# A change to a kernel

A Trainium2 kernel in Tile for eight cores. Each change is traced through the code before it is run; then its result is given, and at the end why.

## The inputs

From the reference program:

~~~python
D_MODEL = 1024
BATCH = 1
SEQ = 2048
DEPTH = 2
DEC_BATCH = 1
DEC_SEQ = 512
PAST_LEN = 128
HEAD_DIM = 64
N_HEADS = D_MODEL // HEAD_DIM
N_KV_HEADS = N_HEADS // 4
GROUP = N_HEADS // N_KV_HEADS
ATTN_WIDTH = N_HEADS * HEAD_DIM
KV_WIDTH = N_KV_HEADS * HEAD_DIM
ATTN_IN_WIDTH = 2 * ATTN_WIDTH + 2 * KV_WIDTH
WINDOW = 128
BLOCK = 128
NUM_BUCKETS = 32
MAX_DISTANCE = 128
N_FGROUPS = 4
FGROUP_CH = D_MODEL // N_FGROUPS
FOURIER_WIDTH = D_MODEL
RMS_EPS = 1e-6
N_MIXERS = 2
N_ATTN_LAYERS = (DEPTH + 1) // 2
N_FOURIER_LAYERS = DEPTH // 2
kernel_name = "hybrid_window_gqa_fnet_encoder"
_drawn_inputs = setup_float32
def setup_float32(seed: int = 0) -> dict:
    key = jax.random.key(0)
    ks = jax.random.split(key, 12)
    f32 = jnp.float32
    return {
        "x_prompt": jax.random.normal(ks[0], (BATCH, SEQ, D_MODEL), f32),
        "x_sample": jax.random.normal(ks[1], (DEC_BATCH, DEC_SEQ, D_MODEL), f32),
        "rel_bias": 0.5 * jax.random.normal(ks[2], (NUM_BUCKETS, N_HEADS), f32),
        "attn_norm": 1.0 + 0.02 * jax.random.normal(ks[3], (N_ATTN_LAYERS, D_MODEL), f32),
        "attn_w_in": jax.random.normal(ks[4], (N_ATTN_LAYERS, D_MODEL, ATTN_IN_WIDTH), f32) * D_MODEL ** -0.5,
        "attn_w_out": jax.random.normal(ks[5], (N_ATTN_LAYERS, ATTN_WIDTH, D_MODEL), f32) * ATTN_WIDTH ** -0.5,
        "attn_sink": 0.5 * jax.random.normal(ks[6], (N_ATTN_LAYERS, N_HEADS), f32),
        "fourier_norm": 1.0 + 0.02 * jax.random.normal(ks[7], (N_FOURIER_LAYERS, D_MODEL), f32),
        "fourier_w_gate": jax.random.normal(ks[8], (N_FOURIER_LAYERS, D_MODEL, FOURIER_WIDTH), f32) * D_MODEL ** -0.5,
        "fourier_w_out": jax.random.normal(ks[9], (N_FOURIER_LAYERS, FOURIER_WIDTH, D_MODEL), f32) * FOURIER_WIDTH ** -0.5,
        "final_norm": 1.0 + 0.02 * jax.random.normal(ks[10], (D_MODEL,), f32),
    }
def setup_float32(seed=0):
    import zlib
    import numpy as np
    out = dict(_drawn_inputs(seed))
    spreads = {}
    factors = {'attn_norm': 8.0, 'attn_sink': 8.0, 'fourier_norm': 36.032, 'final_norm': 8.532}
    for name, (base, spread) in spreads.items():
        noise = np.random.default_rng([zlib.crc32(name.encode()), seed]).standard_normal(out[name].shape)
        drawn = base * np.exp(spread * noise) if base else spread * noise
        out[name] = __import__('jax').numpy.asarray(drawn.astype(out[name].dtype))
    for name, factor in factors.items():
        out[name] = (out[name] * factor).astype(out[name].dtype)
    return out
def setup_inputs():
    return {k: jnp.asarray(v).astype(jnp.bfloat16) for k, v in setup_float32(0).items()}
~~~

## The kernel

This version passes the check below.

~~~python
import functools
import math
from contextlib import ExitStack
import ml_dtypes
import numpy as np
from concourse import bass, mybir
from concourse.kernels.custom_comms.operand import DstId, remote_transfer
from concourse.libnrt import (
    TRN2_NUM_CORES_PER_NODE,
    PhysicalAddress,
    get_dma_mask_from_physical,
    logical_to_physical_core_id,
)
AF = mybir.ActivationFunctionType
ALU = mybir.AluOpType
BF = mybir.dt.bfloat16
F16 = mybir.dt.float16
F32 = mybir.dt.float32
GROUP = [list(range(8))]
BIG = 1e30
def input_shard_spec():
    rows = (None, ("core_a", "core_b", "hbm"), None)
    return {"x_prompt": rows, "x_sample": rows}
@functools.cache
def _physical(node_parity):
    return tuple(logical_to_physical_core_id(lg, node_parity, trn_type="TRN2") for lg in range(TRN2_NUM_CORES_PER_NODE))
@functools.cache
def _route(node_parity, phys, to_rank_of):
    table = _physical(node_parity)
    logical = table.index(phys)
    rank = logical % 8
    dst = table[logical - rank + to_rank_of % 8]
    pa = PhysicalAddress.from_phys(dst)
    return DstId(rid=pa.rid, pnc=pa.pnc), get_dma_mask_from_physical(phys, dst)
def _rank(node_parity, phys):
    return _physical(node_parity).index(phys) % 8
def _some(mask, n, turn):
    bits = [e for e in range(16) if mask >> e & 1]
    bits = bits[-n:] if turn % 2 else bits[:n]
    return sum(1 << e for e in bits)
def _bucket(rel):
    half = 16
    n = -rel
    ret = (n < 0).astype(np.int32) * half
    n = np.abs(n)
    max_exact = half // 2
    large = max_exact + (
        np.log(np.maximum(n, 1) / max_exact) / math.log(128 / max_exact) * (half - max_exact)
    ).astype(np.int32)
    large = np.minimum(large, half - 1)
    return ret + np.where(n < max_exact, n, large)
def _constants():
    c = {}
    rel = np.arange(512) - 127 - 128
    hot = np.zeros((33, 512))
    inside = np.abs(rel) <= 128
    bucket = _bucket(rel)
    hot[bucket[inside], np.nonzero(inside)[0]] = -1.0
    hot[32, ~inside] = BIG
    c["hot"] = hot.astype(ml_dtypes.bfloat16)
    tab = np.zeros((8, 322))
    tab[0, 320] = BIG
    tab[7, 321] = BIG
    for r in range(8):
        pos = 64 * (r - 2) + np.arange(320)
        tab[r, :320][(pos < 0) | (pos >= 512)] = BIG
    c["tab"] = tab.astype(ml_dtypes.bfloat16)
    c["idn"] = np.eye(128).astype(np.float16)
    eye = np.eye(128)
    c["flip"] = (0.5 * np.stack([eye[::-1], np.kron(np.eye(2), np.eye(64)[::-1])], 1)).astype(ml_dtypes.bfloat16)
    ch = np.arange(256)[:, None]
    w = []
    for lo in (0, 64):
        k = np.arange(lo, lo + 65)[None, :]
        w += [np.cos(2 * np.pi * ch * k / 256) * 2, np.sin(2 * np.pi * ch * k / 256) * 2]
    w = np.concatenate(w, 1).reshape(2, 128, 260).transpose(1, 0, 2)
    c["cdft"] = np.ascontiguousarray(w).astype(np.float16)
    def seq(S, parts, nrt):
        r = np.arange(S // 4)[:, None]
        m = np.arange(S // 4)[None, :]
        out = []
        for n1 in range(4):
            th = 2 * np.pi * ((r * (4 * m + n1)) % S) / S
            out += [np.cos(th), -np.sin(th)]
        a = np.stack(out) / math.sqrt(S)
        a = a.reshape(4, 2, nrt, parts, S // 4).transpose(3, 0, 1, 2, 4)
        return np.ascontiguousarray(a).astype(np.float16)
    c["sdp"] = seq(2048, 128, 4)
    c["sds"] = seq(512, 64, 2)
    return c
def kernel(tc, ins, outs):
    nc = tc.nc
    C = {k: nc.inline_tensor(v, name="c_" + k) for k, v in _constants().items()}
    win = ins["attn_w_in"][0].rearrange("(kt p) n -> p kt n", p=128)
    TT = [(0, 128), (1, 128), (2, 64)]
    with ExitStack() as ctx:
        enter = ctx.enter_context
        sb = enter(tc.tile_pool(name="sb", bufs=1))
        wk = enter(tc.tile_pool(name="wk", bufs=5))
        ps = enter(tc.tile_pool(name="ps", bufs=1, space=bass.MemoryType.PSUM))
        E = mybir.EngineType
        enter(tc.manual_schedule(engines={E.PE, E.Activation, E.DVE, E.SP, E.Pool}))
        c1 = ExitStack()
        l1 = c1.enter_context(tc.tile_pool(name="l1", bufs=1))
        NB = {"s": 3, "t": 2, "o": 1, "p": 2}
        rr = [0]
        def psum(shape, dt=F32, tag=None):
            if tag is None:
                tag = "sptsposp"[rr[0] % 8]
                rr[0] += 1
            return ps.tile(shape, dt, name="ps_" + tag, tag=tag, bufs=NB[tag])
        def w16(shape, name, dt=BF):
            return wk.tile(shape, dt, name=name, tag="w16")
        def evac(out, in_, eng):
            if eng == "v":
                nc.vector.tensor_copy(out, in_)
            elif eng == "g":
                nc.gpsimd.tensor_copy(out, in_)
            else:
                nc.scalar.copy(out, in_)
        xt = l1.tile([128, 3, 1024], BF, name="xt")
        xp = ins["x_prompt"][0].rearrange("(t p) d -> p t d", p=128)
        idf = sb.tile([128, 128], F16, name="idf")
        gin = l1.tile([8, 128], BF, name="gin")
        gin2 = l1.tile([8, 128], BF, name="gin2")
        wkv = l1.tile([128, 8, 512], BF, name="wkv")
        wrb = l1.tile([33, 16], BF, name="wrb")
        hot = l1.tile([33, 512], BF, name="hot")
        msk = l1.tile([128, 322], BF, name="msk")
        sink = l1.tile([128, 16], BF, name="sink")
        sinks = l1.tile([128, 8], BF, name="sinks")
        flip = l1.tile([128, 2, 128], BF, name="flip")
        cdft = sb.tile([128, 2, 260], F16, name="cdft")
        gfb = sb.tile([128, 1024], BF, name="gfb")
        wq = w16([128, 8, 1024], "wq")
        wg = w16([128, 8, 1024], "wg")
        nc.sync.dma_start(out=xt[:, 0], in_=xp[:, 0])
        nc.scalar.dma_start(out=gin[:], in_=ins["attn_norm"][0].rearrange("(k p) -> k p", p=128))
        nc.gpsimd.dma_start(out=idf[:], in_=C["idn"][:])
        nc.sync.dma_start(out=xt[:, 1], in_=xp[:, 1])
        nc.scalar.dma_start(out=wrb[0:32], in_=ins["rel_bias"][:, :])
        nc.scalar.dma_start(out=hot[:], in_=C["hot"][:])
        nc.sync.dma_start(out=xt[0:64, 2], in_=ins["x_sample"][0])
        nc.sync.dma_start(out=wkv[:, :, 256:512], in_=win[:, :, 1280:1536])
        nc.sync.dma_start(out=wkv[:, :, 0:256], in_=win[:, :, 1024:1280])
        nc.sync.dma_start(out=wq[:, :, 0:512], in_=win[:, :, 0:512])
        pid = nc.gpsimd.partition_id()
        warm = l1.tile([128, 512], BF, name="warm")
        nc.vector.memset(warm[:], 0.0)
        eps = sb.tile([128, 1], F32, name="eps")
        nc.vector.memset(eps[:], 1024e-6)
        one = sb.tile([128, 2], F32, name="one")
        nc.vector.memset(one[:], 1.0)
        def table(func):
            nc.scalar.activation(one[:, 1:2], one[:, 0:1], func)
        table(AF.Sqrt)
        ones = sb.tile([128, 128], BF, name="ones")
        nc.vector.memset(ones[:], 1.0)
        wp = psum([128, 512], tag="p")
        for _ in range(14):
            nc.tensor.matmul(wp[:], lhsT=warm[:, 0:128], rhs=warm[:], start=True, stop=True)
        kl = l1.tile([128, 2, 320], F16, name="kl")
        Vw = l1.tile([128, 4, 256], BF, name="Vw")
        Vs = l1.tile([128, 3, 256], BF, name="Vs")
        vl = l1.tile([128, 768], BF, name="vl")
        kTw = l1.tile([128, 2, 512], F16, name="kTw")
        kTs = l1.tile([128, 2, 5, 64], F16, name="kTs")
        shake = l1.tile([128, 2], F32, name="shake")
        cc_stack = ExitStack()
        cc = cc_stack.enter_context(tc.collective(
            replica_groups=GROUP, shared_outs=[kTw[:], kTs[:], Vw[:], Vs[:], shake[:]], sems=3))
        idb = sb.tile([128, 128], BF, name="idb")
        nc.vector.tensor_copy(idb[:], idf[:])
        nc.vector.memset(wrb[32:33], 1.0)
        gT = sb.tile([128, 16], F32, name="gT")
        gT32 = sb.tile([128, 8], F32, name="gT32")
        gp = psum([128, 16], BF, tag="p")
        nc.tensor.transpose(gp[:, 0:8], gin[:], idb[0:8, 0:8])
        nc.vector.tensor_scalar(gT32[:], gp[:, 0:8], 32.0, None, op0=ALU.mult)
        hT = l1.tile([128, 8, 320], F16, name="hT", tag="hT")
        ss = sb.tile([128, 3], F32, name="ss")
        inv = sb.tile([128, 3], F32, name="inv")
        lined = nc.dram_tensor("lined", [16, 512], BF)
        tps, h0s = [], []
        def normed(t, n):
            sqj = l1.tile([128, 1024], BF, name="sqj", bufs=1)
            h0 = l1.tile([128, 1024], F16, name="h0", bufs=2)
            nc.scalar.activation(sqj[0:n], xt[0:n, t], AF.Square, accum_out=ss[0:n, t:t + 1])
            nc.scalar.activation(inv[0:n, t:t + 1], ss[0:n, t:t + 1], AF.Sqrt, bias=eps[0:n])
            nc.vector.reciprocal(inv[0:n, t:t + 1], inv[0:n, t:t + 1])
            nc.vector.tensor_scalar(h0[0:n], xt[0:n, t], inv[0:n, t:t + 1], None, op0=ALU.mult)
            tp = psum([128, 8, 128], F16, tag="tpt"[t])
            for kt in range(8):
                nc.tensor.transpose(tp[:, kt, 0:n], h0[0:n, kt * 128:kt * 128 + 128], idf[0:n, 0:n])
            tps.append(tp)
        def scaled(t, n, vec):
            cols = slice(t * 128, t * 128 + n)
            nc.vector.tensor_tensor(hT[:, 0:vec, cols], tps[t][:, 0:vec, 0:n],
                                    gT32[:, 0:vec].unsqueeze(2).to_broadcast([128, vec, n]), op=ALU.mult)
            for kt in range(vec, 8):
                nc.scalar.activation(hT[:, kt, cols], tps[t][:, kt, 0:n], AF.Copy, scale=gT32[:, kt:kt + 1])
        lp = psum([16, 512], tag="s")
        nc.tensor.matmul(lp[:], lhsT=wrb[:], rhs=hot[:], start=True, stop=True)
        normed(0, 128)
        line = l1.tile([16, 512], BF, name="line")
        nc.vector.tensor_copy(line[:], lp[:])
        nc.sync.dma_start(out=lined[:], in_=line[:])
        normed(1, 128)
        scaled(0, 128, 8)
        normed(2, 64)
        scaled(1, 128, 4)
        scaled(2, 64, 8)
        table(AF.Exp)
        nc.gpsimd.dma_start(out=msk[:], in_=C["tab"][bass.ds(pid, 1), :].partition_broadcast(128))
        nc.gpsimd.dma_start(out=sink[:], in_=ins["attn_sink"][0:1, :].partition_broadcast(128))
        sk = ins["attn_sink"][0:1, :].rearrange("o (k x h) -> o k x h", k=2, x=2)
        for x in range(2):
            for k in range(2):
                nc.gpsimd.dma_start(out=sinks[x * 64:(x + 1) * 64, k * 4:k * 4 + 4],
                                    in_=sk[0:1, k, x, :].partition_broadcast(64))
        nc.gpsimd.dma_start(out=flip[:], in_=C["flip"][:])
        nc.gpsimd.dma_start(out=gin2[:], in_=ins["fourier_norm"][0].rearrange("(k p) -> k p", p=128))
        qz = l1.tile([128, 8, 128], F16, name="qz")
        nc.gpsimd.memset(qz[:], 0.0)
        tabp = l1.tile([128, 16, 5, 128], BF, name="tabp")
        def toep(h0, hn, j0, jn, qn):
            base = lined[h0:h0 + hn, :]
            return bass.AP(tensor=base.tensor, offset=base.offset + 128 - qn + j0, ap=[[1, qn], [512, hn], [1, jn]])
        for k in range(2):
            nc.sync.dma_start(out=tabp[:, k * 8:k * 8 + 8, 1:4].rearrange("p h c j -> p h (c j)"), in_=toep(k * 8, 8, 0, 384, 128))
        tabs = l1.tile([128, 8, 320], BF, name="tabs")
        moves = [
            {1: [z for k in range(2) for z in ((kl[:, k, 128:256], kTw[:, k, 0:128]), (kl[:, k, 256:320], kTs[:, k, 1]))],
             -1: [z for k in range(2) for z in ((kl[:, k, 0:128], kTw[:, k, 384:512]), (kl[:, k, 256:320], kTs[:, k, 3]))],
             2: [(kl[:, k, 256:320], kTs[:, k, 0]) for k in range(2)],
             -2: [(kl[:, k, 256:320], kTs[:, k, 4]) for k in range(2)]},
            {1: [(vl[:, 256:512], Vw[:, 0]), (vl[0:64, 512:768], Vs[64:128, 0])],
             -1: [(vl[:, 0:256], Vw[:, 3]), (vl[0:64, 512:768], Vs[64:128, 1])],
             2: [(vl[0:64, 512:768], Vs[0:64, 0])],
             -2: [(vl[0:64, 512:768], Vs[0:64, 2])]},
        ]
        def project_v(t, n, tag, eng):
            p = psum([128, 256], tag=tag)
            for kt in range(8):
                nc.tensor.matmul(p[0:n], lhsT=hT[:, kt, t * 128:t * 128 + n], rhs=wkv[:, kt, 256:512],
                                 start=kt == 0, stop=kt == 7)
            evac(vl[0:n, t * 256:t * 256 + 256], p[0:n], eng)
        project_v(0, 128, "s", "s")
        project_v(1, 128, "s", "s")
        for kp in range(2):
            p = psum([128, 320], tag="so"[kp])
            for kt in range(8):
                nc.tensor.matmul(p[:], lhsT=wkv[:, kt, kp * 128:kp * 128 + 128], rhs=hT[:, kt, :],
                                 start=kt == 0, stop=kt == 7)
            evac(kl[:, kp], p[:], "sv"[kp])
        project_v(2, 64, "t", "s")
        for arm in tc.SwitchCoreId([E.Pool], n=512):
            par, phys = arm.node_id_4 & 1, arm.pa.phys
            me = _rank(par, phys)
            routes = {d: _route(par, phys, me + d) for d in (1, -1, 2, -2)}
            masks, taken = {}, 0
            for d in sorted(routes, key=lambda d: bin(routes[d][1]).count("1")):
                masks[d] = _some(routes[d][1] & ~taken, 4, 0)
                taken |= masks[d]
            for kind in range(2):
                sends = []
                for d, pieces in moves[kind].items():
                    to = routes[d][0]
                    sends.append(bass.RemoteDMATransfer(
                        dma_engine_mask=masks[d],
                        pieces=[([src], [bass.Dst(dst, rid=to.rid, pnc=to.pnc, write_sem=cc.sems[kind].sem)])
                                for src, dst in pieces]))
                cc.remote_dma_fused(sends)
        nc.gpsimd.memset(wq[0:1, 0, 512:513], 0.0)
        cc.wait_inc(cc.sems[0], 16, acquire=[kTw[:], kTs[:]])
        cc.wait_inc(cc.sems[1], 16, acquire=[Vw[:], Vs[:]])
        passed = cc.remote_sem_update_broadcast(cc.sems[2]).ins
        nc.sync.dma_start(out=wq[:, :, 512:1024], in_=win[:, :, 512:1024])
        nc.sync.dma_start(out=wg[:, :, 0:512], in_=win[:, :, 1536:2048])
        for x in range(2):
            for k in range(2):
                nc.sync.dma_start(out=tabs[x * 64:x * 64 + 64, k * 4:k * 4 + 4], in_=toep(k * 8 + x * 4, 4, 0, 320, 64))
        nc.sync.dma_start(out=wg[:, :, 512:1024], in_=win[:, :, 2048:2560])
        wo = w16([128, 8, 1024], "wo")
        nc.sync.dma_start(out=wo[:], in_=ins["attn_w_out"][0].rearrange("(kt p) n -> p kt n", p=128))
        nsk = l1.tile([128, 16], F32, name="nsk")
        nc.vector.tensor_scalar(nsk[:], sink[:], -1.0, None, op0=ALU.mult)
        nsks = l1.tile([128, 8], F32, name="nsks")
        nc.vector.tensor_scalar(nsks[:], sinks[:], -1.0, None, op0=ALU.mult)
        edge = l1.tile([128, 2], F32, name="edge")
        nc.gpsimd.tensor_copy(Vw[:, 1:3].rearrange("p b n -> p (b n)"), vl[:, 0:512])
        nc.gpsimd.tensor_copy(kTs[:, :, 2], kl[:, :, 256:320])
        nc.gpsimd.tensor_copy(Vs[0:64, 1], vl[0:64, 512:768])
        def finish_tables():
            nc.vector.tensor_copy(edge[:], msk[:, 320:322])
            for k in range(2):
                tb = tabp[:, k * 8:k * 8 + 8]
                nc.vector.tensor_copy(tb[:, :, 0], tb[:, :, 1])
                nc.vector.tensor_scalar(tb[:, :, 1], tb[:, :, 1], edge[:, 0:1], None, op0=ALU.add)
                nc.vector.tensor_scalar(tb[:, :, 4], tb[:, :, 3], edge[:, 1:2], None, op0=ALU.add)
        sg = l1.tile([128, 8, 320], BF, name="sg")
        def project_gate(i):
            p = psum([128, 320], tag="p")
            for kt in range(8):
                nc.tensor.matmul(p[:], lhsT=wg[:, kt, i * 128:i * 128 + 128], rhs=hT[:, kt, :],
                                 start=kt == 0, stop=kt == 7)
            def act():
                th = l1.tile([128, 320], BF, name="th", bufs=2)
                nc.scalar.activation(th[:], p[:], AF.Tanh, scale=0.5)
                return lambda: nc.vector.scalar_tensor_tensor(sg[:, i], th[:], 1.0, p[:], op0=ALU.add, op1=ALU.mult)
            return act
        qT = l1.tile([128, 8, 256], F16, name="qT")
        def project_q(i):
            kp, h = i // 4, i % 4
            p = psum([128, 320], tag="p")
            for kt in range(8):
                for x in range(2):
                    hd = kp * 8 + x * 4 + h
                    nc.tensor.matmul(p[x * 64:x * 64 + 64], lhsT=wq[:, kt, hd * 64:hd * 64 + 64], rhs=hT[:, kt, :],
                                     start=kt == 0, stop=kt == 7)
            def act():
                nc.scalar.activation(qT[:, i, :].rearrange("p (b q) -> p b q", b=2),
                                     p[:, 0:256].rearrange("p (b q) -> p b q", b=2)[:, :, ::-1], AF.Copy, scale=-0.125)
                def vec():
                    for x in range(2):
                        nc.vector.tensor_scalar(qz[x * 64:x * 64 + 64, i, x * 64:x * 64 + 64],
                                                p[x * 64:x * 64 + 64, 256:320][:, ::-1], -0.125, None, op0=ALU.mult)
                return vec
            return act
        og_box = []
        class Group:
            pass
        def score(g, k):
            p = psum([128, 384], tag="s")
            g.pr.append(p)
            if g.b < 2:
                i, x = g.kp * 4 + 2 * g.hh + k // 2, k % 2
                rows = slice(x * 64, x * 64 + 64)
                nc.tensor.matmul(p[:], lhsT=qT[rows, i, g.b * 128:g.b * 128 + 128],
                                 rhs=kTw[rows, g.kp, g.b * 128:g.b * 128 + 384], start=True, stop=True)
            else:
                nc.tensor.matmul(p[:, 0:320], lhsT=qz[:, g.kp * 4 + k],
                                 rhs=kTs[:, g.kp].rearrange("p c k -> p (c k)"), start=True, stop=True)
        def start_softmax(g):
            g.pr = []
            g.n = n = 384 if g.b < 2 else 320
            g.s = s = l1.tile([128, 4, 388], F32, name="s", bufs=2)
            g.P = l1.tile([128, 4, 388], BF, name="P", bufs=2)
            g.neg = l1.tile([128, 4], F32, name="neg", bufs=3)
            g.sm = l1.tile([128, 4], F32, name="sm", bufs=3)
            if g.b < 2:
                sc = nsk[:].rearrange("p (k x h) -> p k h x", k=2, x=2)[:, g.kp, 2 * g.hh:2 * g.hh + 2]
                nc.vector.tensor_copy(s[:, :, n:n + 1].rearrange("p (h x) o -> p h (x o)", x=2), sc)
            else:
                nc.vector.tensor_copy(s[:, :, n:n + 1], nsks[:, g.kp * 4:g.kp * 4 + 4].unsqueeze(2))
        def biased(g, k):
            s, neg = g.s, g.neg
            if g.b < 2:
                hd = g.kp * 8 + (k % 2) * 4 + 2 * g.hh + k // 2
                nc.vector.tensor_tensor_reduce(
                    out=s[:, k, 0:384].rearrange("p (c k) -> p c k", k=128),
                    in0=g.pr[k][:].rearrange("p (c k) -> p c k", k=128),
                    in1=tabp[:, hd, 1:4] if g.b == 0 else tabp[:, hd, 0::2], scale=1.0,
                    scalar=nsk[:, hd:hd + 1], op0=ALU.add, op1=ALU.min, accum_out=neg[:, k:k + 1])
            else:
                i = g.kp * 4 + k
                nc.vector.tensor_tensor_reduce(out=s[:, k, 0:320], in0=g.pr[k][:, 0:320], in1=tabs[:, i], scale=1.0,
                                               scalar=nsks[:, i:i + 1], op0=ALU.add, op1=ALU.min,
                                               accum_out=neg[:, k:k + 1])
        def exps(g, k):
            nc.scalar.activation(g.P[:, k, 0:g.n + 1], g.s[:, k, 0:g.n + 1], AF.Exp, bias=g.neg[:, k:k + 1], scale=-1.0,
                                 accum_out=g.sm[:, k:k + 1])
        def norm(g):
            g.D = l1.tile([128, 4, 128], BF, name="D", bufs=2)
            nc.vector.reciprocal(g.sm[:], g.sm[:])
            fl = flip[:, 0 if g.b < 2 else 1]
            nc.gpsimd.tensor_tensor(g.D[:], fl.unsqueeze(1).to_broadcast([128, 4, 128]),
                                    g.sm[:].unsqueeze(2).to_broadcast([128, 4, 128]), op=ALU.mult)
        def transposed(g, kb):
            m = 64 if g.b == 2 and kb == 2 else 128
            g.tp[kb] = tp = psum([128, 4, 128], tag="t")
            for k in range(4):
                nc.tensor.matmul(tp[0:m, k], lhsT=g.P[:, k, kb * 128:kb * 128 + m], rhs=g.D[:, k], start=True, stop=True)
        def moved(g, kb, eng):
            m = 64 if g.b == 2 and kb == 2 else 128
            evac(g.PT[0:m, kb], g.tp[kb][0:m], eng)
        def values(g):
            n = 128 if g.b < 2 else 64
            g.o = psum([128, 2, 128], tag="o")
            for x in range(2):
                kv = 2 * g.kp + x
                for kb in range(3):
                    for e in range(2):
                        out = g.o[e * 64:e * 64 + 64, x]
                        if g.b < 2:
                            nc.tensor.matmul(out, lhsT=Vw[:, g.b + kb, kv * 64:kv * 64 + 64], rhs=g.PT[:, kb, 2 * e + x],
                                             start=kb == 0, stop=kb == 2)
                        else:
                            m = 64 if kb == 2 else 128
                            nc.tensor.matmul(out, lhsT=Vs[0:m, kb, kv * 64:kv * 64 + 64],
                                             rhs=g.PT[0:m, kb, e::2, x * 64:x * 64 + 64],
                                             start=kb == 0, stop=kb == 2)
        def gated(g):
            og = og_box[0]
            if g.b < 2:
                cols = slice(g.b * 128, g.b * 128 + 128)
                v = lambda t: t[:, g.kp * 4 + g.hh:g.kp * 4 + g.hh + 3:2, cols]
                nc.vector.tensor_tensor(v(og), g.o[:], v(sg), op=ALU.mult)
            else:
                v = lambda t: t[:, g.kp * 4:g.kp * 4 + 4, 256:320]
                nc.vector.tensor_tensor(v(og), g.o[:].rearrange("p x (h q) -> p (x h) q", h=2), v(sg), op=ALU.mult)
        groups = []
        for kp in range(2):
            for b, hh in ((0, 0), (1, 0), (0, 1), (1, 1), (2, 0)):
                g = Group()
                g.b, g.kp, g.hh = b, kp, hh
                groups.append(g)
        for g, after in zip(groups, groups[1:] + [None]):
            g.after = after
        fill = {0: "g0", 1: "g2", 2: "g1 q4", 3: "g3 q5", 4: "q6", 5: "q7 g4", 6: "g6", 7: "g5", 8: "g7"}
        def project(f):
            return (project_q if f[0] == "q" else project_gate)(int(f[1]))
        for i in range(4):
            project_q(i)()()
        finish_tables()
        nc.vector.tensor_copy(kTw[:, :, 128:384], kl[:, :, 0:256])
        og = l1.tile([128, 8, 320], BF, name="og")
        og_box.append(og)
        def masked_tables(i):
            nc.gpsimd.tensor_tensor(tabs[:, i], tabs[:, i], msk[:, 0:320], op=ALU.add)
        g = groups[0]
        start_softmax(g)
        for k in range(4):
            score(g, k)
            biased(g, k)
            exps(g, k)
        for k in range(len(groups) + 1):
            old = groups[k - 1] if k else None
            cur = groups[k] if k < len(groups) else None
            new = cur.after if cur else None
            names = fill.get(k, "").split()
            if old:
                old.tp = {}
                old.PT = l1.tile([128, 3, 4, 128], BF, name="PT", bufs=2)
                transposed(old, 0)
                transposed(old, 1)
                moved(old, 0, "s")
                moved(old, 1, "v")
            if cur:
                norm(cur)
            if new:
                start_softmax(new)
                for j in range(3):
                    score(new, j)
            if old:
                transposed(old, 2)
                moved(old, 2, "s")
            a = project(names[0]) if names else None
            if new:
                biased(new, 0)
                exps(new, 0)
                biased(new, 1)
                exps(new, 1)
                score(new, 3)
            if old:
                values(old)
            b = project(names[1]) if len(names) > 1 else None
            av = a() if a else None
            if new:
                biased(new, 2)
                exps(new, 2)
                biased(new, 3)
                exps(new, 3)
            if av:
                av()
            if old:
                gated(old)
            if b:
                b()()
            if k < 4:
                masked_tables(2 * k)
                masked_tables(2 * k + 1)
        cc.wait_inc(cc.sems[2], passed.remote_sem_inc(), acquire=[shake[:]])
        cc_stack.close()
        gp2 = psum([128, 16], BF, tag="p")
        nc.tensor.transpose(gp2[:, 0:8], gin2[:], idb[0:8, 0:8])
        nc.vector.tensor_copy(gT[:, 8:16], gp2[:, 0:8])
        nc.sync.dma_start(out=cdft[:], in_=C["cdft"][:])
        nc.sync.dma_start(out=gfb[:], in_=ins["final_norm"].rearrange("(o d) -> o d", o=1).partition_broadcast(128))
        wg2 = w16([128, 8, 4, 4, 64], "wg2")
        g2s = ins["fourier_w_gate"][0].rearrange("(kt p) (g x c) -> p kt g x c", p=128, g=4, x=4)
        for kt in range(8):
            nc.sync.dma_start(out=wg2[:, kt, :, 0], in_=g2s[:, kt, :, 0])
            nc.sync.dma_start(out=wg2[:, kt, :, 1], in_=g2s[:, kt, :, 3])
            nc.sync.dma_start(out=wg2[:, kt, :, 2:4], in_=g2s[:, kt, :, 1:3])
        sdpt = [w16([128, 2, 2, 4, 512], "sdp%d" % i, F16) for i in range(2)]
        for i in range(2):
            nc.sync.dma_start(out=sdpt[i][:], in_=C["sdp"][:, i::2])
        wo2 = w16([128, 8, 1024], "wo2")
        o2s = ins["fourier_w_out"][0].rearrange("(g x c) n -> c g x n", g=4, x=4)
        o2d = wo2[:].rearrange("p (g e) n -> p g e n", e=2)
        nc.sync.dma_start(out=o2d[0:64, :, 0], in_=o2s[:, :, 0])
        nc.sync.dma_start(out=o2d[64:128, :, 0], in_=o2s[:, :, 3])
        nc.sync.dma_start(out=o2d[0:64, :, 1], in_=o2s[:, :, 1])
        nc.sync.dma_start(out=o2d[64:128, :, 1], in_=o2s[:, :, 2])
        x1 = sb.tile([128, 8, 320], BF, name="x1")
        xg = sb.tile([128, 8, 320], BF, name="xg")
        table(AF.Sqrt)
        sst = psum([128, 4], tag="t")
        sqa = l1.tile([128, 320], F32, name="sqa")
        sqb = l1.tile([128, 320], BF, name="sqb")
        def sums(mo, sq):
            if mo:
                nc.vector.tensor_tensor(sqb[:] if mo == 7 else sqa[:], sqa[:], sq[:], op=ALU.add)
            else:
                nc.vector.tensor_copy(sqa[:], sq[:])
        prev = None
        for mo in range(8):
            p = psum([128, 320], tag="spp"[mo % 3])
            for kt in range(8):
                nc.tensor.matmul(p[:], lhsT=wo[:, kt, mo * 128:mo * 128 + 128], rhs=og[:, kt, :], start=kt == 0, stop=False)
            for t, n in TT:
                nc.tensor.matmul(p[:, t * 128:t * 128 + n], lhsT=xt[0:n, t, mo * 128:mo * 128 + 128], rhs=idb[0:n, 0:n],
                                 start=False, stop=t == 2)
            sq = l1.tile([128, 320], BF, name="sq", bufs=2)
            nc.scalar.activation(sq[:], p[:], AF.Square)
            nc.scalar.activation(xg[:, mo], p[:], AF.Copy, scale=gT[:, 8 + mo:9 + mo])
            nc.vector.tensor_copy(x1[:, mo], p[:])
            if prev is not None:
                sums(*prev)
            prev = (mo, sq)
        sums(*prev)
        for t, n in TT:
            nc.tensor.matmul(sst[0:n, t:t + 1], lhsT=sqb[:, t * 128:t * 128 + n], rhs=ones[:, 0:1], start=True, stop=True)
        invt = sb.tile([128, 4], F32, name="invt")
        nc.vector.memset(invt[:], 1.0)
        nc.scalar.activation(invt[:, 0:2], sst[:, 0:2], AF.Sqrt, bias=eps[:])
        nc.scalar.activation(invt[0:64, 2:3], sst[0:64, 2:3], AF.Sqrt, bias=eps[0:64])
        nc.vector.reciprocal(invt[:], invt[:])
        table(AF.Silu)
        invd = sb.tile([128, 3, 128], BF, name="invd")
        for t, n in TT:
            nc.vector.tensor_scalar(invd[0:n, t, 0:n], idb[0:n, 0:n], invt[0:n, t:t + 1], None, op0=ALU.mult)
        invB = sb.tile([128, 320], BF, name="invB")
        c1.close()
        l2 = enter(tc.tile_pool(name="l2", bufs=1))
        s1p = l2.tile([128, 8, 2, 130], BF, name="s1p")
        s1s = l2.tile([64, 8, 130], BF, name="s1s")
        for t, n in (TT[2], TT[0], TT[1]):
            for g in range(4):
                p = psum([128, 260])
                for k in range(2):
                    nc.tensor.matmul(p[0:n], lhsT=xg[:, 2 * g + k, t * 128:t * 128 + n], rhs=cdft[:, k],
                                     start=k == 0, stop=k == 1)
                pv = p[0:n].rearrange("p (e f) -> p e f", e=2)
                dst = s1p[:, 2 * g:2 * g + 2, t] if t < 2 else s1s[:, 2 * g:2 * g + 2]
                if g % 2:
                    nc.vector.tensor_scalar(dst, pv, invt[0:n, t:t + 1], None, op0=ALU.mult)
                else:
                    nc.scalar.activation(dst, pv, AF.Copy, scale=invt[0:n, t:t + 1])
        h2 = l2.tile([128, 8, 320], BF, name="h2")
        p = psum([128, 320], tag="t")
        for t, n in TT:
            nc.tensor.matmul(p[:, t * 128:t * 128 + n], lhsT=ones[0:n], rhs=invd[0:n, t, 0:n], start=True, stop=True)
        nc.scalar.copy(invB[:], p[:])
        for kt in range(8):
            nc.vector.tensor_tensor(h2[:, kt], xg[:, kt], invB[:], op=ALU.mult)
        sds = l2.tile([64, 4, 2, 2, 128], F16, name="sds")
        nc.sync.dma_start(out=sds[:], in_=C["sds"][:])
        d1p = l2.tile([128, 8, 2, 130], BF, name="d1p")
        d1s = l2.tile([64, 8, 130], BF, name="d1s")
        with tc.collective(replica_groups=GROUP, shared_outs=[d1p[:], d1s[:]], sems=2) as cc:
            b = cc.remote_dma_broadcast_einops(d1s[:], s1s[:], remote_sem=cc.sems[1], rearrange="R p S f -> S p R f")
            a = cc.remote_dma_broadcast_einops(d1p[:].rearrange("p r t f -> p r (t f)"),
                                               s1p[:].rearrange("p r t f -> p r (t f)"),
                                               remote_sem=cc.sems[0], rearrange="R p S f -> S p R f")
            cc.wait_inc(cc.sems[1], b, acquire=[d1s[:]])
            cc.wait_inc(cc.sems[0], a, acquire=[d1p[:]])
        sg2 = l2.tile([128, 8, 320], BF, name="sg2")
        for R in range(8):
            p = psum([128, 320])
            g, e = R // 2, R % 2
            for kt in range(8):
                nc.tensor.matmul(p[:], lhsT=wg2[:, kt, g, 2 * e:2 * e + 2].rearrange("p x c -> p (x c)"), rhs=h2[:, kt, :],
                                 start=kt == 0, stop=kt == 7)
            nc.scalar.activation(sg2[:, R], p[:], AF.Silu, scale=32.0)
        table(AF.Sqrt)
        def butterflies(d, n, rt, name):
            y = l2.tile([n, 4, rt, 130], BF, name="y" + name)
            nc.vector.tensor_tensor(y[:, 0], d[0], d[2], op=ALU.add)
            nc.vector.tensor_tensor(y[:, 2], d[1], d[3], op=ALU.add)
            nc.vector.tensor_tensor(y[:, 1], d[0], d[2], op=ALU.subtract)
            nc.vector.tensor_tensor(y[:, 3], d[1], d[3], op=ALU.subtract)
            T = l2.tile([n, 4, 2, rt, 128], BF, name="T" + name)
            def a(i, r):
                return y[:, i, :, 64:0:-1] if r else y[:, i, :, 0:64]
            def b(i, r):
                return y[:, i, :, 129:65:-1] if r else y[:, i, :, 65:129]
            def neg(o, u, v):
                nc.vector.scalar_tensor_tensor(o, u, -1.0, v, op0=ALU.mult, op1=ALU.subtract)
            def tt(o, u, v, op):
                nc.vector.tensor_tensor(o, u, v, op=op)
            lo, hi = slice(0, 64), slice(64, 128)
            add, sub = ALU.add, ALU.subtract
            tt(T[:, 0, 0, :, lo], a(0, 0), a(2, 0), add)
            tt(T[:, 0, 0, :, hi], a(0, 1), a(2, 1), add)
            tt(T[:, 0, 1, :, lo], b(0, 0), b(2, 0), add)
            neg(T[:, 0, 1, :, hi], b(0, 1), b(2, 1))
            tt(T[:, 2, 0, :, lo], a(0, 0), a(2, 0), sub)
            tt(T[:, 2, 0, :, hi], a(0, 1), a(2, 1), sub)
            tt(T[:, 2, 1, :, lo], b(0, 0), b(2, 0), sub)
            tt(T[:, 2, 1, :, hi], b(2, 1), b(0, 1), sub)
            tt(T[:, 1, 0, :, lo], a(1, 0), b(3, 0), sub)
            tt(T[:, 1, 0, :, hi], a(1, 1), b(3, 1), add)
            tt(T[:, 1, 1, :, lo], a(3, 0), b(1, 0), add)
            tt(T[:, 1, 1, :, hi], a(3, 1), b(1, 1), sub)
            tt(T[:, 3, 0, :, lo], a(1, 0), b(3, 0), add)
            tt(T[:, 3, 0, :, hi], a(1, 1), b(3, 1), sub)
            tt(T[:, 3, 1, :, lo], b(1, 0), a(3, 0), sub)
            neg(T[:, 3, 1, :, hi], b(1, 1), a(3, 1))
            return T
        def seqdft(T, rt, const_of, M, dst):
            dv = dst[:].rearrange("p j (m f) -> p j m f", f=4)
            for n1 in (0, 2, 1, 3):
                p = psum([128, M])
                for ab in range(2):
                    for r in range(rt):
                        nc.tensor.matmul(p[:], lhsT=T[:, n1, ab, r], rhs=const_of(n1, ab, r),
                                         start=ab == 0 and r == 0, stop=ab == 1 and r == rt - 1)
                evac(dv[:, :, :, n1], p[:].rearrange("p (j m) -> p j m", j=8), "s" if n1 % 2 else "v")
        s2p = l2.tile([128, 8, 256], BF, name="s2p")
        s2s = l2.tile([128, 8, 64], BF, name="s2s")
        d2p = l2.tile([128, 8, 256], BF, name="d2p")
        d2s = l2.tile([128, 8, 64], BF, name="d2s")
        u = l2.tile([128, 8, 320], BF, name="u")
        dqs = d1s[:].rearrange("p (q e) f -> p q e f", q=4)
        Ts = butterflies([dqs[:, q] for q in range(4)], 64, 2, "s")
        seqdft(Ts, 2, lambda n1, ab, r: sds[:, n1, ab, r], 128, s2s)
        with tc.collective(replica_groups=GROUP, shared_outs=[d2s[:]], sems=1) as cc:
            b = cc.remote_dma_broadcast_einops(d2s[:], s2s[:], remote_sem=cc.sems[0], rearrange="R p S f -> S p R f")
            cc.wait_inc(cc.sems[0], b, acquire=[d2s[:]])
        dq = d1p[:].rearrange("p (q r) t f -> p q (r t) f", q=4)
        Tp = butterflies([dq[:, q] for q in range(4)], 128, 4, "p")
        seqdft(Tp, 4, lambda n1, ab, r: sdpt[n1 % 2][:, n1 // 2, ab, r], 512, s2p)
        with tc.collective(replica_groups=GROUP, shared_outs=[d2p[:]], sems=1) as cc:
            a = cc.remote_dma_broadcast_einops(d2p[:], s2p[:], remote_sem=cc.sems[0], rearrange="R p S f -> S p R f")
            cc.wait_inc(cc.sems[0], a, acquire=[d2p[:]])
        fo = l2.tile([128, 3, 1024], BF, name="fo")
        ss2 = l2.tile([128, 3, 2], F32, name="ss2")
        inv2 = l2.tile([128, 3], F32, name="inv2")
        gf32 = l2.tile([128, 1024], BF, name="gf32")
        nc.vector.tensor_scalar(gf32[:], gfb[:], 32.0, None, op0=ALU.mult)
        def final(t, n):
            cols = slice(t * 128, t * 128 + n)
            nc.vector.tensor_tensor(u[:, :, cols], d2s[:] if t == 2 else d2p[:, :, cols], sg2[:, :, cols], op=ALU.mult)
            pp = []
            for hf in range(2):
                p = psum([128, 512])
                for R in range(8):
                    nc.tensor.matmul(p[0:n], lhsT=u[:, R, cols], rhs=wo2[:, R, hf * 512:hf * 512 + 512],
                                     start=R == 0, stop=False)
                for k in range(4):
                    nc.tensor.matmul(p[0:n, k * 128:k * 128 + 128], lhsT=x1[:, hf * 4 + k, cols], rhs=idb[:],
                                     start=False, stop=k == 3)
                sqj = l2.tile([128, 512], BF, name="sqj2", bufs=2)
                nc.scalar.activation(sqj[0:n], p[0:n], AF.Square, accum_out=ss2[0:n, t, hf:hf + 1])
                pp.append(p)
            nc.gpsimd.tensor_tensor(inv2[0:n, t:t + 1], ss2[0:n, t, 0:1], ss2[0:n, t, 1:2], op=ALU.add)
            nc.scalar.activation(inv2[0:n, t:t + 1], inv2[0:n, t:t + 1], AF.Sqrt, bias=eps[0:n])
            nc.vector.reciprocal(inv2[0:n, t:t + 1], inv2[0:n, t:t + 1])
            for hf in range(2):
                nc.vector.scalar_tensor_tensor(fo[0:n, t, hf * 512:hf * 512 + 512], pp[hf][0:n], inv2[0:n, t:t + 1],
                                               gf32[0:n, hf * 512:hf * 512 + 512], op0=ALU.mult, op1=ALU.mult)
        spid = nc.sync.partition_id()
        G = {t: w16([n, 8, 1024], "G%d" % t) for t, n in TT}
        def gather(cc, sem, t, n):
            for arm in tc.SwitchCoreId([mybir.EngineType.Pool], n=512):
                par, phys = arm.node_id_4 & 1, arm.pa.phys
                me = _rank(par, phys)
                to, mask = _route(par, phys, 0)
                cc.remote_dma_fused([
                    remote_transfer(dst_ids=[to], dma_engine_mask=_some(mask, 8, me), remote_sem=sem.sem,
                                    src=fo[0:n, t], dst=G[t][:, me])
                ])
                if me == 0:
                    cc.wait_inc(sem, 64, acquire=[G[t][:]])
            with tc.If(spid == 0):
                if t < 2:
                    nc.sync.dma_start(out=outs[0][0].rearrange("(r t p) d -> t p r d", r=8, t=2)[t], in_=G[t][:])
                else:
                    nc.sync.dma_start(out=outs[1][0].rearrange("(r p) d -> p r d", r=8), in_=G[t][:])
        with tc.collective(replica_groups=GROUP, shared_outs=[G[t][:] for t in range(3)], sems=3) as cc:
            for t, n in (TT[2], TT[0], TT[1]):
                final(t, n)
                gather(cc, cc.sems[t], t, n)
~~~

## The check

Each version is built for the chip and then run in the instruction-level simulator with its race detector on. The run must end, and the outputs must be finite and agree with the reference within bounds. A version can fail by a data race, a semaphore race, a deadlock, NaN or inf, wrong values, a read of memory that it has not written, or a refusal by the build. The simulator fills memory that was never written with NaN and refuses most reads of bytes that still belong to an earlier tile. Tile gives a tile its slot at its first write; tiles of one tag take their slots in the order in which the code first writes them, while other ready work may be reordered; a deadlock over slots is found when the kernel is built.

## Change 1, to the kernel above

~~~diff
--- before.py
+++ after.py
@@ -143,7 +143,6 @@
         nc.sync.dma_start(out=xt[0:64, 2], in_=ins["x_sample"][0])
         nc.sync.dma_start(out=wkv[:, :, 256:512], in_=win[:, :, 1280:1536])
         nc.sync.dma_start(out=wkv[:, :, 0:256], in_=win[:, :, 1024:1280])
-        nc.sync.dma_start(out=wq[:, :, 0:512], in_=win[:, :, 0:512])
         pid = nc.gpsimd.partition_id()
         warm = l1.tile([128, 512], BF, name="warm")
         nc.vector.memset(warm[:], 0.0)
@@ -157,7 +156,7 @@
         ones = sb.tile([128, 128], BF, name="ones")
         nc.vector.memset(ones[:], 1.0)
         wp = psum([128, 512], tag="p")
-        for _ in range(14):
+        for _ in range(9):
             nc.tensor.matmul(wp[:], lhsT=warm[:, 0:128], rhs=warm[:], start=True, stop=True)
         kl = l1.tile([128, 2, 320], F16, name="kl")
         Vw = l1.tile([128, 4, 256], BF, name="Vw")
@@ -205,6 +204,7 @@
         line = l1.tile([16, 512], BF, name="line")
         nc.vector.tensor_copy(line[:], lp[:])
         nc.sync.dma_start(out=lined[:], in_=line[:])
+        nc.sync.dma_start(out=wq[:, :, 0:512], in_=win[:, :, 0:512])
         normed(1, 128)
         scaled(0, 128, 8)
         normed(2, 64)
@@ -226,8 +226,9 @@
         def toep(h0, hn, j0, jn, qn):
             base = lined[h0:h0 + hn, :]
             return bass.AP(tensor=base.tensor, offset=base.offset + 128 - qn + j0, ap=[[1, qn], [512, hn], [1, jn]])
-        for k in range(2):
+        def load_tabp(k):
             nc.sync.dma_start(out=tabp[:, k * 8:k * 8 + 8, 1:4].rearrange("p h c j -> p h (c j)"), in_=toep(k * 8, 8, 0, 384, 128))
+        load_tabp(0)
         tabs = l1.tile([128, 8, 320], BF, name="tabs")
         moves = [
             {1: [z for k in range(2) for z in ((kl[:, k, 128:256], kTw[:, k, 0:128]), (kl[:, k, 256:320], kTs[:, k, 1]))],
@@ -246,13 +247,13 @@
                                  start=kt == 0, stop=kt == 7)
             evac(vl[0:n, t * 256:t * 256 + 256], p[0:n], eng)
         project_v(0, 128, "s", "s")
-        project_v(1, 128, "s", "s")
         for kp in range(2):
             p = psum([128, 320], tag="so"[kp])
             for kt in range(8):
                 nc.tensor.matmul(p[:], lhsT=wkv[:, kt, kp * 128:kp * 128 + 128], rhs=hT[:, kt, :],
                                  start=kt == 0, stop=kt == 7)
             evac(kl[:, kp], p[:], "sv"[kp])
+        project_v(1, 128, "s", "s")
         project_v(2, 64, "t", "s")
         for arm in tc.SwitchCoreId([E.Pool], n=512):
             par, phys = arm.node_id_4 & 1, arm.pa.phys
@@ -272,11 +273,13 @@
                                 for src, dst in pieces]))
                 cc.remote_dma_fused(sends)
         nc.gpsimd.memset(wq[0:1, 0, 512:513], 0.0)
+        nc.gpsimd.memset(tabp[0:1, 8, 1, 0:1], 0.0)
         cc.wait_inc(cc.sems[0], 16, acquire=[kTw[:], kTs[:]])
         cc.wait_inc(cc.sems[1], 16, acquire=[Vw[:], Vs[:]])
         passed = cc.remote_sem_update_broadcast(cc.sems[2]).ins
         nc.sync.dma_start(out=wq[:, :, 512:1024], in_=win[:, :, 512:1024])
         nc.sync.dma_start(out=wg[:, :, 0:512], in_=win[:, :, 1536:2048])
+        load_tabp(1)
         for x in range(2):
             for k in range(2):
                 nc.sync.dma_start(out=tabs[x * 64:x * 64 + 64, k * 4:k * 4 + 4], in_=toep(k * 8 + x * 4, 4, 0, 320, 64))
@@ -291,13 +294,13 @@
         nc.gpsimd.tensor_copy(Vw[:, 1:3].rearrange("p b n -> p (b n)"), vl[:, 0:512])
         nc.gpsimd.tensor_copy(kTs[:, :, 2], kl[:, :, 256:320])
         nc.gpsimd.tensor_copy(Vs[0:64, 1], vl[0:64, 512:768])
-        def finish_tables():
-            nc.vector.tensor_copy(edge[:], msk[:, 320:322])
-            for k in range(2):
-                tb = tabp[:, k * 8:k * 8 + 8]
-                nc.vector.tensor_copy(tb[:, :, 0], tb[:, :, 1])
-                nc.vector.tensor_scalar(tb[:, :, 1], tb[:, :, 1], edge[:, 0:1], None, op0=ALU.add)
-                nc.vector.tensor_scalar(tb[:, :, 4], tb[:, :, 3], edge[:, 1:2], None, op0=ALU.add)
+        def finish_tables(k):
+            if k == 0:
+                nc.vector.tensor_copy(edge[:], msk[:, 320:322])
+            tb = tabp[:, k * 8:k * 8 + 8]
+            nc.vector.tensor_copy(tb[:, :, 0], tb[:, :, 1])
+            nc.vector.tensor_scalar(tb[:, :, 1], tb[:, :, 1], edge[:, 0:1], None, op0=ALU.add)
+            nc.vector.tensor_scalar(tb[:, :, 4], tb[:, :, 3], edge[:, 1:2], None, op0=ALU.add)
         sg = l1.tile([128, 8, 320], BF, name="sg")
         def project_gate(i):
             p = psum([128, 320], tag="p")
@@ -312,7 +315,7 @@
         qT = l1.tile([128, 8, 256], F16, name="qT")
         def project_q(i):
             kp, h = i // 4, i % 4
-            p = psum([128, 320], tag="p")
+            p = psum([128, 320], tag="t" if i < 2 else "p")
             for kt in range(8):
                 for x in range(2):
                     hd = kp * 8 + x * 4 + h
@@ -420,9 +423,8 @@
         fill = {0: "g0", 1: "g2", 2: "g1 q4", 3: "g3 q5", 4: "q6", 5: "q7 g4", 6: "g6", 7: "g5", 8: "g7"}
         def project(f):
             return (project_q if f[0] == "q" else project_gate)(int(f[1]))
-        for i in range(4):
-            project_q(i)()()
-        finish_tables()
+        vec = [project_q(i)() for i in range(3)]
+        finish_tables(0)
         nc.vector.tensor_copy(kTw[:, :, 128:384], kl[:, :, 0:256])
         og = l1.tile([128, 8, 320], BF, name="og")
         og_box.append(og)
@@ -434,7 +436,12 @@
             score(g, k)
             biased(g, k)
             exps(g, k)
+        vec.append(project_q(3)())
+        for v in vec:
+            v()
         for k in range(len(groups) + 1):
+            if k == 2:
+                finish_tables(1)
             old = groups[k - 1] if k else None
             cur = groups[k] if k < len(groups) else None
             new = cur.after if cur else None
~~~

### Trace

1. Hunks in order.
- Head loads: `nc.sync.dma_start(out=wq[:, :, 0:512], ...)` leaves the early SP list (tile `wq`, tag `w16`).
- Warm-up matmuls on `wp` (tag `p`) go from 14 to 9.
- The same `wq` load reappears on SP behind the store of `line` to `lined`.
- `tabp` loads become `load_tabp(k)`; only heads 0-7 are loaded early.
- `project_v(1)` moves behind the two K projections (PSUM tags `s`, `o`).
- New Pool memset of `tabp[0:1, 8, 1, 0:1]` after the remote sends; `load_tabp(1)` on SP after the `wg` half.
- `finish_tables` takes `k`; `edge` is written only at `k == 0`.
- `project_q` uses tag `t` for `i < 2`.
- q0-q2 run without their last closure; q3 comes after group 0's scores; then all four closures run. `finish_tables(1)` runs at the top of trip 2.

2. Load of `wq`. Does tag `w16` still hand out slots in the same order? First writes: `wq` at the moved DMA, then `wg` at its first-half DMA, then `wo`. The Pool write `wq[0:1, 0, 512:513]` comes later in the code than the moved DMA, and covers column 512, outside 0:512. Order is kept.

3. Could the moved DMA stall SP for ever? SP now waits in `out=lined[:], in_=line[:]` before it. `line` needs DVE's copy of `lp`, which needs PE's matmul over `wrb` and `hot`. Those come from ACT-queue DMAs and a DVE memset. DVE reaches the copy behind `normed(0)`, which needs `xt[:, 0]`, first on SP, and the ACT statistics. Nothing there reads `wq`. The first reader is `project_q(0)`, far below. It closes.

4. Warm-up. Each trip has `start=True, stop=True` on the same `wp`, and nothing reads `wp`. Nine trips leave nothing different downstream.

5. Projection order and tag `s` (3 slots). First writes: `lp`, v0, k0, v1, in place of `lp`, v0, v1, k0. The fourth, v1, needs `lp` free, which DVE's copy into `line` gives. k1 takes the one `o` slot, v2 a `t` slot. Evacuations: v0, k0, v1, v2 on ACT in the order of the matmuls; k1 on DVE. `moves[0]` reads `kl`, `moves[1]` reads `vl`, and both are fully evacuated in the code before the `SwitchCoreId` block. K reads all 320 columns of `hT`, written by `scaled(0)`, `scaled(1)`, `scaled(2)` above. Closed.

6. The second half of `tabp`. The memset writes partition 0, head 8, block 1, column 0, one bf16 in SBUF: legal for Pool. `load_tabp(1)` writes heads 8:16, blocks 1:4, hence that element too. Is the zero left in the table? The DMA is later in the code and overlaps the memset, so Tile orders memset, then DMA, a write-after-write dependency. The zero is overwritten. Against `load_tabp(0)` the memset is disjoint: heads 0-7 against 8.

7. Is there a cycle through Pool? Pool order: sends, memset `wq`, memset `tabp`, the waits on `cc.sems[0]` and `cc.sems[1]`. Both memsets stand before the waits, and no core's sends depend on `load_tabp(1)`. SP waits for the memsets, then issues `wq` half 2, `wg` half 1, `load_tabp(1)`, `tabs`. The source `lined` was stored earlier on SP. The Trainium skill's DMA page says that two DMAs on one queue are not ordered for a read after a write, so the completion must be waited for; Tile tracks `lined` through the AP's tensor, and `tabs` has the same kind of read. No cycle.

8. Readers of the second half. Group order: indices 0-4 have `kp=0`, 5-9 `kp=1`. `biased` uses `hd = g.kp * 8 + ...`: 0-7 for `kp=0`. Group 5 is `new` in trip 4, whereas `finish_tables(1)` runs at the top of trip 2 on DVE. So head 8's blocks 0, 1 and 4 are formed before the first read. For `k=0`, `finish_tables(0)` precedes `biased(g, 0)`, and writes `edge` from `msk`; trip 2 reuses `edge`, which nobody else writes. In each call block 0 copies block 1 before block 1 is altered, as before. No head is skipped and none receives the edge twice.

9. Could `finish_tables(1)` block DVE in a cycle? It waits only for `load_tabp(1)`, behind DMAs that wait for Pool memsets. Neither waits on DVE work of trips 0 or 1; `masked_tables` and `norm` put Pool work later than the memsets. Closed.

10. Tag `t` (2 slots). First writes: `tps[2]`, v2, q0, q1. q0 needs `tps[2]` free, given by `scaled(2, 64, 8)` (DVE). q1 needs v2's ACT evacuation. Both precede it. Next `t` use: `transposed(old, 0)` in trip 1. Its slot is q0's, freed by q0's closure; the closures all run before trip 0 on DVE. A [128, 320] fp32 tile is 1280 bytes, one bank.

11. Tag `p` (2 slots). First writes: `wp`, `gp`, `tps[0]`, `tps[1]`, q2, q3, then gate 0. q2 and q3 take the slots of `tps[0]` and `tps[1]`, read out by `scaled`. Is q3 starved with q2 still held? No, there are two slots, so q2 and q3 coexist. Gate 0 needs q2's closure, which is in DVE's stream before trip 0. Had q0 and q1 stayed in `p`, q2 would have waited on closures behind scores; tag `t` removes that.

12. In-order streams under `manual_schedule`. PE: q0, q1, q2, scores 0-3, q3. Score 3 needs an `s` slot, from `biased(g, 0)`. DVE: `finish_tables(0)`, `kTw` copy, `start_softmax`, `biased` 0-3, closures 0-3. `biased(g, 0)` needs score 0 and `tabp`, nothing from q3. Closure 3 needs q3, after score 3, which needs only `biased(g, 0)`. ACT: q0-q2 copies, exps 0-3, q3's copy; exps need `biased`. The graph has no loop.

13. Are `qT` and `qz` written before use? Group 0 has `kp=0, hh=0`: `i = 0 + k // 2`, so 0, 0, 1, 1; both come from q0 and q1's ACT copies. Groups 2 and 3 use i = 2, 3; group 2's scores come in trip 1, after q2 and q3. `qz` rows i = 0-3 are first read by group 4, `new` in trip 3; the closures ran before trip 0. q4 and q5 come in trips 2 and 3, group 5's scores in trip 4. `qz` was zeroed on Pool before the sends.

14. Names. `vec = [project_q(i)() for i in range(3)]` collects the inner functions; each closes over its own `p` and `i`. `vec` in `scaled` is a parameter, and the `def vec()` is local to `act`. Loop variable `v` does not reach `gated`, where `v` is local. `project(f)` still calls all layers in the main loop: `a()` then `av()`, or `b()()`. No late-binding fault.

15. PSUM sharing. ACT's q copy and DVE's closure read the same bank; Tile serializes same-bank pairs of different engines, and the two come in code order. The q matmuls' two open groups lie in partitions 0-63 and 64-127, different quadrants, which by the Trainium skill's PSUM page are independent under `first_mm`. Moving to tag `t` alters neither.

16. Weighing. Buffers keep their sizes and semaphores their increments. The riskiest new access is the late `tabp` half, with a placeholder memset: closed by the full-overlap DMA and by `if k == 2: finish_tables(1)` two trips ahead of its first read in trip 4. The deferred PSUM reads close with the tag split and the closures before trip 0. No fault was found; the forecast is a pass.

Verdict before the run: it passes the check (chance of passing: 94 in 100).

### Result

The version passed the check.

## Why change 1 passed

A near version deadlocked:

~~~text
concourse.bass_interp.DeadlockException: Deadlock detected!
Tile ps_p_1382 (needed by I-1383, InstMatmult from kernel.py::322) is waiting for a slot of tag 'p' of pool 'ps' (bufs=2); all of that tag's slots are held by ps_p_1346, ps_p_1364.
Tile sdp1_2221 (needed by I-2223, InstDMACopy from kernel.py::505) is waiting for a slot of tag 'w16' of pool 'wk' (bufs=5); all of that tag's slots are held by sdp0_2220, wg2_2195, wg_122, wo_1334, wq_121.
If the tiles on a line above must be live at the same time, raise bufs= for their tag or give some of them another tag.
[cut]
~~~

From that version to this one:

~~~diff
--- before.py
+++ after.py
@@ -316,5 +316,5 @@
         def project_q(i):
             kp, h = i // 4, i % 4
-            p = psum([128, 320], tag="p")
+            p = psum([128, 320], tag="t" if i < 2 else "p")
             for kt in range(8):
                 for x in range(2):
~~~

The risky spot is the deferral of the last closures: q0, q1 and q2 are projected first, and their `vec` closures run on DVE only after group 0's scores. Each closure reads the projection's PSUM tile, so the tile keeps its slot until then.

Tag `p` has two slots (`"p": 2`). The near version took all three tiles from it. PE must do q2 before the scores, q2 waits for a slot, the slots are held by q0 and q1, their closures stand on DVE behind `biased`, and `biased` needs the scores. That is a cycle; the rule that a tag holds only `bufs` live tiles comes from the code and the message.

The message agrees: `ps_p_1382` waits while `ps_p_1346` and `ps_p_1364` hold both slots. By the hunk above, which starts at line 316 with `def project_q(i):`, line 322 is that function's matmul. The names are 18 apart, which is one tile, 16 matmuls and one activation, so they are q2, q0 and q1. The second line, `sdp1_2221`, likely follows: `wq` stays held because the q matmuls cannot finish.

The printed line `tag="t" if i < 2 else "p"` puts q0 and q1 in the two `t` slots, which `scaled(2, 64, 8)` and v2's evacuation free, leaving `p` for q2 and q3. All four closures then run before trip 0, ahead of the next `t` request in trip 1 and gate 0's `p` request.

The trace in hindsight. Step 11 decided it, with step 12: "Had q0 and q1 stayed in `p`, q2 would have waited on closures behind scores" is what the near version's message shows.

False details: steps 10 and 11 misread `"tpt"[t]`. Step 11's "`tps[0]`, `tps[1]`, q2, q3" should have only `tps[1]` in `p`, after `wp` and `gp`; "q2 and q3 take the slots of `tps[0]` and `tps[1]`" cannot hold, since `tps[0]` is tag `t`. Step 10's "First writes: `tps[2]`, v2, q0, q1" omits `tps[0]`, first in `t`. Step 7 lists "the waits" in Pool order, but by default `cc.wait_inc` executes nothing and holds no engine. None of this alters the outcome. The pass settles steps 6 to 9 for the simulator; the chip was not run.

To carry over. When a change postpones the last reader of several PSUM tiles past later PE work, count the tiles live at once against the tag's `bufs`, and check whether the postponed reader itself waits for that PE work.
